# A change to a kernel

A Trainium2 kernel in raw Bass. Each change is traced through the code before it is run; then its result is given, and at the end why.

## The inputs

From the reference program:

~~~python
D_MODEL = 1024
BATCH = 1
SEQ = 512
DEPTH = 1
GRID_W = 64
CTX_LEN = 256
N_DA_HEADS = 4
DA_HEAD_DIM = 64
DA_V_DIM = 2 * DA_HEAD_DIM
QK_WIDTH = N_DA_HEADS * 2 * DA_HEAD_DIM
ATTN_WIDTH = N_DA_HEADS * DA_V_DIM
N_FOURIER_GROUPS = 4
FOURIER_GROUP_DIM = 128
FOURIER_WIDTH = N_FOURIER_GROUPS * FOURIER_GROUP_DIM
MIX_WIDTH = ATTN_WIDTH + FOURIER_WIDTH
IN_PROJ_WIDTH = 2 * QK_WIDTH + ATTN_WIDTH + FOURIER_WIDTH
ROPE_THETA = 10000.0
ROPE_AXIS_DIM = DA_HEAD_DIM // 2
Q_BLOCK = 128
N_GROUPS = 4
EXPERTS_PER_GROUP = 8
N_EXPERTS = N_GROUPS * EXPERTS_PER_GROUP
TOP_K = 2
D_EXPERT = 512
MOE_BLOCK = 128
N_MOD = 6
EPS = 1e-6
SB_HEADS = 8
SB_HEAD_DIM = 64
SB_WIDTH = SB_HEADS * SB_HEAD_DIM
SB_BLOCK = 128
GDN_HEADS = 4
GDN_HEAD_DIM = 128
GDN_WIDTH = GDN_HEADS * GDN_HEAD_DIM
GDN_CHUNK = 64
CONV_K = 4
SPLIT_SIZES = (3 * SB_WIDTH, SB_WIDTH, 3 * GDN_WIDTH, GDN_WIDTH, GDN_HEADS, GDN_HEADS, D_MODEL, D_MODEL)
_drawn_inputs = setup_inputs
def setup_inputs(seed=0):
    out = dict(first_inputs(seed))
    for name, value in second_inputs(seed + 1).items():
        if name != "x":
            out[name + "_2"] = value
    return out
def setup_inputs(seed=0):
    import zlib
    import numpy as np
    out = dict(_drawn_inputs(seed))
    spreads = {}
    factors = {'g_mix_norm': 7.408,
     'g_ffn_norm': 3.528,
     'lambda_q1': 8.0,
     'lambda_k1': 8.0,
     'lambda_k2': 36.392,
     'g_subln': 8.0,
     'b_router_group': 8.0,
     'b_router_expert': 6.302}
    for name, (base, spread) in spreads.items():
        noise = np.random.default_rng([zlib.crc32(name.encode()), seed]).standard_normal(out[name].shape)
        drawn = base * np.exp(spread * noise) if base else spread * noise
        out[name] = __import__('jax').numpy.asarray(drawn.astype(out[name].dtype))
    for name, factor in factors.items():
        out[name] = (out[name] * factor).astype(out[name].dtype)
    return out
~~~

## The kernel

This version passes the check below. Parts that the changes do not touch are left out, as marked.

~~~python
import math
from contextlib import ExitStack
import concourse.bass as bass
from concourse import mybir
import numpy as np
F32 = mybir.dt.float32
I32 = mybir.dt.int32
U32 = mybir.dt.uint32
ALU = mybir.AluOpType
ACT = mybir.ActivationFunctionType
AX = mybir.AxisListType
P = 128
D = 1024
KD = D // P
S = 512
NT = S // P
CTX = 256
NC = CTX // P
# ... lines 19 to 26 left out
NO_TOKEN = 4096
# ... lines 28 to 31 left out
CHUNK = 64
EXP_AND_LOG = 6
LAMBDA_INIT = 0.8 - 0.6 * math.exp(-0.3 * 0)
B_ADA0, B_F, B_ADA1, B_V, B_ADA2, B_Q, B_K, B_WOUT = 0, 4, 5, 9, 10, 14, 15, 16
B_MOE = 18
B_SECOND = B_MOE + 3 * NEXP
SECOND = ["q", "k", "v", "gate_s", "gk", "gv", "gq", "gate_g", "ms0", "w_branch_sb_2", "ms1", "mg0", "w_branch_gdn_2", "mg1"]
RING2 = 4
CLEARED = {"cs": 1, "qscale": 3, "qz": 5, "fill": 6, "xg": 9, "stage": 10, "wab": 11, "qs": 13, "state": 16}
BROADCAST = {"lambda": 1, "gt1": 3, "ffn": 11, "rbias": 12, "postb": 13}
def from_where(**counts):
    out, n = {}, 0
    for name, steps in counts.items():
        out[name] = n
        n += steps
    return out
# ... lines 48 to 54 stand in the diff
def count_steps(kinds):
    out = {}
    for pair in range(2):
        for lv, group in kinds:
            for p in range(2):
                for kind in group:
                    key = (kind, 2 * pair + p) + ((lv,) if lv else ())
                    out[key] = len(out) + 1
    return out
SOLVE_MM = count_steps([(0, ["grow", "kk"]), (0, ["brow", "qk"]), (0, ["k", "v"]), (0, ["u0"])]
                       + [(lv, g) for lv in range(1, 6) for g in (["y"], ["t", "u"] if lv < 5 else ["u"])]
                       + [(0, ["u", "w"])])
SOLVE_DVE = count_steps([(0, ["dec", "egl", "half"]), (0, ["mt", "intra", "qe", "u0"]), (0, ["krhs", "kdec", "vrhs"]), (0, ["t0"])]
                        + [(lv, ["t", "u"] if lv < 5 else ["u"]) for lv in range(1, 6)] + [(0, ["w"])])
STICK_PLAN = []
for _h in range(8):
# ... lines 71 to 120 left out
def program(nc, a, t, out, scratch):
    ctx = ExitStack()
    made = {}
    def sem(name):
        if name not in made:
            made[name] = ctx.enter_context(nc.semaphore(name))
        return made[name]
    with ctx:
        ring = ctx.enter_context(nc.sbuf_tensor("ring", [P, RING, BLK], F32))
        arena = ctx.enter_context(nc.sbuf_tensor("arena", [P, 28560], F32))
# ... lines 131 to 149 left out
        xc = at(4096, NT + NC, D)
# ... lines 151 to 165 left out
        wcs = at(19456, H, 2, P)
# ... lines 167 to 196 left out
        gsub = col(108)
        gsub8 = col(109)
        mhc = modc.rearrange("p q (j m) -> p j q m", j=4)
        h2 = at(4096, NT, D)
        h2T = at(13312, 2, KD, P)
# ... lines 202 to 212 left out
        tabs = at(24320, 3, ROUNDS * NEXP).bitcast(I32)
# ... lines 214 to 219 left out
        dg = rv(176, NT, 4)
        pen = rv(192, NT, 4)
        gm, gi, gs, m1, m2, i1, i2 = (rv(208 + 4 * n, NT) for n in range(7))
        d2, den2, r2, pg, pos = (rv(236 + 4 * n, NT) for n in range(5))
        wgt = col(120, 2 * NT).rearrange("p (k q) -> p k q", k=2)
# ... lines 225 to 234 left out
        rki = rv(1328, 2 * NT).bitcast(I32)
        eki = rv(1336, 2 * NT).bitcast(I32)
        lo = rv(1344, 2 * NT).bitcast(I32)
        hi = rv(1352, 2 * NT).bitcast(I32)
        slot = rv(1360, 2 * NT).bitcast(I32)
        cnt = rv(1376, NEXP)
        val = rv(1408, 2 * NT).bitcast(I32)
        fill = ROT.bitcast(I32)
        flagf = col(130)
        flag = col(131).bitcast(I32)
        xg = at(4096, 2, 512)
# ... lines 246 to 249 left out
        ye = at(8192, 2, 512)
        ixr = at(9216, 2, 1).bitcast(U32)
        ixw = at(9220, 2, 1).bitcast(U32)
# ... lines 253 to 283 left out
        colsab = col(300, 48).rearrange("p (q c h) -> p q c h", q=NT, c=3)
        bg = col(348, 16).rearrange("p (q h) -> p q h", q=NT)
        egc = col(364, 16).rearrange("p (q h) -> p q h", q=NT)
# ... lines 287 to 299 left out
        stage = at(28032, P)
# ... lines 301 to 304 left out
        prew = col(248, KD)
# ... lines 306 to 334 left out
                    yield cols(a["w_in_2"][0], COLS2[name])
                else:
                    yield a[name][0].rearrange("(k p) n -> p k n", p=P)
            for j in range(2):
                yield cols(a["w_out_2"][0], 512 * j)
        def expert_weights(e):
            one = bass.ds(e, 1)
            return (a["w_gate"][0, one].rearrange("a (k p) n -> p (a k) n", p=P),
                    a["w_up"][0, one].rearrange("a (k p) n -> p (a k) n", p=P),
                    a["w_down"][0, one].rearrange("a (k p) n -> p (a k) n", p=P))
        def oz(q):
            return rope.rearrange("p a b -> p (a b)")[:, q * P:(q + 1) * P]
        act_count = [0]
        def act_link(act, ins):
            act_count[0] += 1
            ins.then_inc(sem("act_chain"), 1)
            act.wait_ge(sem("act_chain"), act_count[0])
        def act_norm(act, n):
            act.wait_ge(sem("gss_mm"), n + 1)
            if n >= 2:
                act.wait_ge(sem("gnormed"), n - 1)
            act_link(act, nc.scalar.activation(cv[:, n % 2, :], bank(GSS[n % 3]), ACT.Ln, bias=eps))
            if n < H:
                nc.scalar.activation(cv[:, n % 2, :], cv[:, n % 2, :], ACT.Exp, scale=-0.5).then_inc(sem("gexp"), 1)
            else:
                nc.scalar.activation(cv[:, n % 2, :], cv[:, n % 2, :], ACT.Exp, scale=-0.5, bias=qscale).then_inc(sem("gexp"), 1)
        def act_prT(act, i):
            act.wait_ge(sem("pr_turned"), i + 1)
            if i >= 1:
                act.wait_ge(sem("o_mm"), i)
            nc.scalar.copy(prT.rearrange("p a b -> p (a b)"), banks(4, NKEY)).then_inc(sem("prT"), 1)
        def act_subln(act, h):
            act.wait_ge(sem("o_mm"), NT * (h + 1))
            for q in range(NT):
                act_link(act, nc.scalar.activation(oh[:, 0:P], ps[:, 6, q * P:(q + 1) * P], ACT.Square,
                                     accum_out=oss[:, q:q + 1]))
            act_link(act, nc.scalar.activation(oln, oss, ACT.Ln, scale=1.0 / P, bias=eps))
            nc.scalar.activation(orstd, oln, ACT.Exp, scale=-0.5).then_inc(sem("rms"), 1)
        @block_.sync
        def _(sp):
# ... lines 375 to 390 left out
            sp.wait_ge(sem("vector_step"), VECTOR_STEP["flag"] + 1)
            more = sp.value_load(flag[0:1, 0:1], min_val=0, max_val=1)
# ... lines 393 to 413 left out
        def _(pool):
            nc.gpsimd.memset(cs, 0.0).then_inc(sem("cleared"), 1)
            nc.gpsimd.memset(eps, EPS).then_inc(sem("cleared"), 1)
            nc.gpsimd.memset(qscale, -0.5 * math.log(P)).then_inc(sem("cleared"), 1)
# ... lines 418 to 420 left out
            for m in range(2):
                o = HD * (1 - m)
                nc.gpsimd.memset(qz[o:o + HD, :, m, :], 0.0).then_inc(sem("cleared"), 1)
# ... lines 424 to 433 left out
            pool.wait_ge(sem("mixa"), H)
            pool.wait_ge(sem("rows_in"), 96)
            flat = rowt.rearrange("p a b -> p (a b)")
            for dst, src in ((gffb, flat[0:1, 0:D]), (gfb, flat[0:1, D:2 * D])):
                nc.gpsimd.partition_broadcast(dst, src, P).then_inc(sem("broadcast"), 1)
            pool.wait_ge(sem("broadcast"), 5)
            for i, (dst, r, j) in enumerate(((gsb, 2, 0), (sh2b, 1, 2), (gt2b, 2, 2))):
                for n in range(2):
                    p0 = 32 * (j + n)
                    nc.gpsimd.partition_broadcast(dst[:, n * 512:n * 512 + 512], modr[p0:p0 + 1, r, :], P).then_inc(sem("broadcast"), 1)
                    pool.wait_ge(sem("broadcast"), 2 * i + n + 6)
            nc.gpsimd.memset(fill, NO_TOKEN).then_inc(sem("cleared"), 1)
            pool.wait_ge(sem("rows_in"), 96)
            nc.gpsimd.partition_broadcast(rbias, rbias[0:1], P).then_inc(sem("broadcast"), 1)
            pool.wait_ge(sem("cleared"), CLEARED["fill"])
# ... lines 449 to 454 stand in the diff
                                        in_=val[:, n:n + 1].bitcast(U32), in_offset=None,
                                        bounds_check=ROUNDS * CAP * NEXP - 1, oob_is_err=False).then_inc(sem("table_set"), 16)
# ... lines 457 to 468 stand in the diff
            def pick(dst, w, k, u):
                nc.gpsimd.tensor_copy(dst[:, u, :], tabs[:, w, bass.ds(k, 1)].bitcast(U32)).then_inc(sem("rows_picked"), 1)
            def gather(u):
                pool.indirect_dma_start(out=xg[:, u, :], out_offset=None, in_=scratch["h2"],
                                        in_offset=bass.IndirectOffsetOnAxis(ap=ixr[:, u, :], axis=0),
                                        bounds_check=last_read, oob_is_err=False).then_inc(sem(f"xg_in_{u}"), 16)
            def scatter(u):
                pool.indirect_dma_start(out=scratch["y"], out_offset=bass.IndirectOffsetOnAxis(ap=ixw[:, u, :], axis=0),
                                        in_=ye[:, u, :], in_offset=None,
                                        bounds_check=last_write, oob_is_err=False).then_inc(sem(f"ye_out_{u}"), 16)
            for u in range(2):
                pick(ixr, 1, u, u)
                pool.wait_ge(sem("rows_picked"), u + 1)
                gather(u)
                scatter(u)
            with pool.Fori(0, NEXP // 2) as i:
                for u in range(2):
                    pool.wait_ge(sem("xg_turned"), 2 * i + (u + 1))
                    pool.wait_ge(sem(f"xg_in_{u}"), 16 * i + 16)
                    pool.wait_ge(sem("vector_step"), VECTOR_STEP["row_numbers"] + 1)
# ... lines 489 to 493 left out
                    pool.wait_ge(sem("vector_step"), VECTOR_STEP["row_numbers"] + 1)
                    pick(ixw, 2, 2 * i + u, u)
                    pool.wait_ge(sem("rows_picked"), 4 * i + (2 * u + 4))
                    pool.wait_ge(sem("ye"), 2 * i + (u + 2))
# ... lines 498 to 502 left out
            more = pool.value_load(flag[0:1, 0:1], min_val=0, max_val=1)
            with pool.If(more > 0):
                with pool.Fori(1, ROUNDS) as r:
                    with pool.Fori(0, NEXP) as e:
                        n = NEXP * r + e - NEXP
                        pick(ixr, 1, r * NEXP + e, 0)
                        pick(ixw, 2, r * NEXP + e, 0)
# ... lines 510 to 516 left out
                        pool.wait_ge(sem("vector_step"), VECTOR_STEP["row_numbers"] + 1)
# ... lines 518 to 521 left out
            nc.gpsimd.memset(wab, 0.0).then_inc(sem("cleared"), 1)
            pool.wait_ge(sem("x3"), NT)
            for m in range(2):
                o = HD * (1 - m)
                pool.wait_ge(sem("cleared"), CLEARED["qs"] - 2 + m)
                nc.gpsimd.memset(qs.rearrange("p (c m) n -> p c m n", m=2)[o:o + HD, :, m, :], 0.0).then_inc(sem("cleared"), 1)
# ... lines 528 to 530 left out
            pool.wait_ge(sem("cleared"), CLEARED["qs"])
# ... lines 532 to 554 left out
            nc.gpsimd.memset(state, 0.0).then_inc(sem("cleared"), 1)
            nc.gpsimd.memset(vE, 0.0).then_inc(sem("cleared"), 1)
            nc.gpsimd.memset(vO, 0.0).then_inc(sem("cleared"), 1)
# ... lines 558 to 560 left out
        def _(act):
# ... lines 562 to 565 left out
            act.wait_ge(sem("vector_step"), VECTOR_STEP["modr_zero"] + 1)
# ... lines 567 to 574 left out
            nc.scalar.activation(ce, c2.rearrange("p m k -> p (m k)"), ACT.Exp, scale=-1.0).then_inc(sem("small_exp"), 1)
            act.wait_ge(sem("block_in_0"), 16)
            act.dma_start(xc[:, 0:NT, :], a["x"][0].rearrange("(q p) n -> p q n", p=P)).then_inc(sem("x_in"), 16)
            act.dma_start(xc[:, NT:NT + NC, :], a["ctx"][0].rearrange("(q p) n -> p q n", p=P)).then_inc(sem("ctx_in"), 16)
            for n in range(NT + NC):
                act.wait_ge(sem("x_in" if n < NT else "ctx_in"), 16)
                act_link(act, nc.scalar.activation(banks(6, D), xc[:, n, :], ACT.Square, accum_out=ss[:, n:n + 1]))
            act.wait_ge(sem("cleared"), CLEARED["qscale"])
            act_link(act, nc.scalar.activation(lnss, ss, ACT.Ln, scale=1.0 / D, bias=eps))
            nc.scalar.activation(rstd, lnss, ACT.Exp, scale=-0.5).then_inc(sem("rms"), 1)
            act.dma_start(rope, t["rope"]).then_inc(sem("more_tables_in"), 16)
            act.dma_start(gsub, a["g_subln"].rearrange("o d -> d o")).then_inc(sem("more_tables_in"), 16)
            act.dma_start(dft_seq, t["dft_seq"]).then_inc(sem("more_tables_in"), 16)
            act.wait_ge(sem("vector_step"), VECTOR_STEP["gains"] + 2)
# ... lines 589 to 592 left out
            act.wait_ge(sem("vector_step"), VECTOR_STEP["lambda_sums"] + 2)
            nc.scalar.activation(lame, lams, ACT.Exp).then_inc(sem("small_exp"), 1)
# ... lines 595 to 620 left out
            for h in range(H):
                for q in range(NT):
                    i = h * NT + q
                    for m in range(2):
# ... lines 625 to 627 left out
                        nc.scalar.activation(ex[:, i % 2, m, :], banks(2 * m, NKEY), ACT.Exp, bias=nmax[:, m:m + 1],
# ... lines 629 to 644 left out
            def turn_inputs(q):
                act.wait_ge(sem("h2"), q + 1)
                act.dma_start(scratch["h2"].rearrange("(q p c) n -> q p (c n)", q=NT, c=2)[q], h2[:, q, :]).then_inc(sem("h2_out"), 16)
                for z in range(2):
                    act.wait_ge(sem("h2_turned"), 2 * q + z + 1)
                    nc.scalar.copy(h2T[:, q % 2, 4 * z:4 * z + 4, :], bank(4 + z).rearrange("p (k n) -> p k n", k=4)).then_inc(sem("h2T"), 1)
            for q in range(NT):
# ... lines 652 to 656 left out
                nc.scalar.activation(rstd[:, q:q + 1], lnss[:, q:q + 1], ACT.Exp, scale=-0.5).then_inc(sem("rms"), 1)
            turn_inputs(NT - 1)
            act.wait_ge(sem("router_diff"), 1)
            nc.scalar.activation(dg, dg, ACT.Exp).then_inc(sem("small_exp"), 1)
            act.wait_ge(sem("router_diff"), 2)
            nc.scalar.activation(d2, d2, ACT.Exp).then_inc(sem("small_exp"), 1)
            act.wait_ge(sem("cleared"), CLEARED["stage"])
            act.wait_ge(sem("tensor_step"), TENSOR_STEP["ranks_mm"] + 1)
            act.dma_start(sq2, t["squares"][:, 6:15, :]).then_inc(sem("sq2_in"), 16)
            act.dma_start(stage[0:48, :], a["conv_w_2"][0].rearrange("i (c p) -> (i c) p", p=P)).then_inc(sem("columns_in"), 16)
            act.dma_start(stage[48:56, :], a["pre_norm_w_2"].rearrange("o (k p) -> (o k) p", p=P)).then_inc(sem("columns_in"), 16)
# ... lines 668 to 670 left out
            for name in ("ye", "more_ye", "more_done"):
                act.sem_inc(sem(name), 1)
            with act.Fori(0, NEXP // 2) as i:
                for u in range(2):
                    act.wait_ge(sem("blocks_used"), 6 * i + (B_MOE + 3 * u + 1))
                    nc.scalar.activation(ge[:, 0, :], bank(2, 256), ACT.Exp, scale=-1.0).then_inc(sem("gate_exp"), 1)
            more = act.value_load(flag[0:1, 0:1], min_val=0, max_val=1)
            with act.If(more > 0):
                with act.Fori(0, (ROUNDS - 1) * NEXP) as n:
                    act.wait_ge(sem("more_gate"), n + 1)
                    nc.scalar.activation(ge[:, 0, :], bank(2, 256), ACT.Exp, scale=-1.0).then_inc(sem("gate_exp"), 1)
            for kind, q in NORMS:
# ... lines 683 to 686 left out
                nc.scalar.activation(out_[:, q:q + 1], logs[:, q:q + 1], ACT.Exp, scale=-0.5).then_inc(sem("rms"), 1)
            act.wait_ge(sem("cleared"), CLEARED["wab"])
# ... lines 689 to 696 left out
            for k in range(KD):
                act.wait_ge(sem("h3_turned"), k + 1)
                act.wait_ge(sem("vector_step"), VECTOR_STEP["prew"] + 1)
                nc.scalar.activation(h3T[:, k, :], bank(k % 4), ACT.Copy, scale=prew[:, k:k + 1]).then_inc(sem("h3T"), 1)
            def rows_ab(act):
                act.wait_ge(sem("columns_in"), 80)
                nc.scalar.activation(nea[0:4], alog[0:4], ACT.Exp).then_inc(sem("small_exp"), 1)
                act.wait_ge(sem("vector_step"), VECTOR_STEP["dt_abs"] + 1)
                act_link(act, nc.scalar.activation(trow2[0:4], trow2[0:4], ACT.Exp, scale=-1.0))
                nc.scalar.activation(trow2[0:4], trow2[0:4], ACT.Ln, bias=ONES[0:4, 0:1]).then_inc(sem("small_exp"), 1)
                act.wait_ge(sem("vector_step"), VECTOR_STEP["rows_zero"] + 1)
                nc.scalar.activation(trow[32:36], ps[32:36, 0, :], ACT.Exp, scale=-1.0).then_inc(sem("small_exp"), 1)
                act.wait_ge(sem("vector_step"), VECTOR_STEP["to_last"] + 1)
                nc.scalar.activation(rows[64:68], trow[0:4], ACT.Exp).then_inc(sem("rows"), 1)
            act.wait_ge(sem("cleared"), CLEARED["qs"])
# ... lines 712 to 722 left out
            def act_z(h):
                for n, kb in enumerate(reversed(range(NT))):
                    act.wait_ge(sem("stick_mm"), 4 * h + n + 1)
                    act_link(act, nc.scalar.activation(ezz[kb], bank(kb, S - kb * P), ACT.Abs))
                    act_link(act, nc.scalar.activation(ezz[kb], ezz[kb], ACT.Exp, scale=-1.0))
                    nc.scalar.activation(ezz[kb], ezz[kb], ACT.Ln, bias=ONES[:, 0:1]).then_inc(sem("stick_ln"), 1)
            def act_suffix(h):
                if h:
                    act.wait_ge(sem("stick_o"), h)
                for n, kb in enumerate(reversed(range(NT))):
                    act.wait_ge(sem("stick_sum"), 4 * h + n + 1)
                    nc.scalar.activation(azz[kb], bank(kb, S - kb * P), ACT.Exp).then_inc(sem("stick_probs"), 1)
            def act_fill(f):
# ... lines 736 to 741 left out
                if f >= 2:
                    act.wait_ge(sem("silu_done"), f - 1)
                nc.scalar.activation(cv[:, f % 2, :], src, ACT.Exp, scale=-1.0).then_inc(sem("silu_exp"), 1)
            for what, n in STICK_PLAN:
                if what == "z":
                    act_z(n)
                elif what == "suffix":
                    act_suffix(n)
                elif what == "fill":
                    act_fill(n)
            def act_merge(f):
                if f % 4 < 3:
                    act.wait_ge(sem("merge_mm"), f + 1 - (f + 1) // 4)
                else:
                    act.wait_ge(sem("blocks_used"), B_SECOND + (9, 11)[f // 4])
                act_link(act, nc.scalar.activation(merged[:, f, :], bank(4 + 2 * (f % 2)), ACT.Exp, scale=-1.0))
                act_link(act, nc.scalar.activation(merged[:, f, :], merged[:, f, :], ACT.Ln, bias=ONES[:, 0:1]))
                nc.scalar.activation(merged[:, f, :], merged[:, f, :], ACT.Exp, scale=-1.0).then_inc(sem("merge_exp"), 1)
# ... lines 760 to 767 stand in the diff
                if n >= 2:
                    act.wait_ge(sem("gss_mm"), n - 1)
                nc.scalar.activation(cu[:, n % 2, :], src, ACT.Square).then_inc(sem("gsq"), 1)
                if n >= 1:
# ... lines 772 to 777 stand in the diff
                    act.wait_ge(sem("solve_mm"), SOLVE_MM["grow", h])
                    if pair:
                        act.wait_ge(sem("solve_dve"), SOLVE_DVE["qe", h - 2])
                    nc.scalar.activation(egrow[:, p, :], bank(2 * p), ACT.Exp).then_inc(sem("egrow"), 1)
                    act.wait_ge(sem("solve_dve"), SOLVE_DVE["dec", h])
                    d_ = dec[:, p, :, :].rearrange("p a b -> p (a b)")
                    nc.scalar.activation(d_, d_, ACT.Exp).then_inc(sem("dec_exp"), 1)
                for n in range(4):
                    merge_at("solve", pair, n)
                for lv in range(1, 6):
                    for p in range(2):
                        n = (5 * pair + lv - 1) * 2 + p
                        act.wait_ge(sem("solve_mm"), SOLVE_MM["y", 2 * pair + p, lv])
                        if lv > 1:
                            act.wait_ge(sem("solve_mm"), SOLVE_MM["u", 2 * pair + p, lv - 1])
                        nc.scalar.copy(Yl[:, p, :, :].rearrange("p a b -> p (a b)"), bank(2 * p + 1)).then_inc(sem("yl"), 1)
# ... lines 794 to 806 left out
            nc.scalar.activation(ors2, oln2, ACT.Exp, scale=-0.5).then_inc(sem("rms"), 1)
            act.wait_ge(sem("og_turned"), H)
            act.dma_start(prow[0:1, :], a["post_norm_w_2"]).then_inc(sem("prow_in"), 16)
            for n in range(KD, 2 * KD):
# ... lines 811 to 817 left out
                nc.scalar.activation(sig[:, n % 2, 0, :], bank(2 * (f % 4)), ACT.Exp, scale=-1.0).then_inc(sem("merge_exp"), 1)
            act.wait_ge(sem("merged"), KD)
            for q in range(NT):
# ... lines 821 to 823 left out
                nc.scalar.activation(frs[:, q:q + 1], fln[:, q:q + 1], ACT.Exp, scale=-0.5).then_inc(sem("rms"), 1)
        @block_.tensor
        def _(pe):
# ... lines 827 to 839 left out
            pe.wait_ge(sem("vector_step"), VECTOR_STEP["silu_c"] + 1)
# ... lines 841 to 849 left out
            pe.wait_ge(sem("vector_step"), VECTOR_STEP["normed"] + NT + NC)
            pe.wait_ge(sem("vector_step"), VECTOR_STEP["wcs"] + 2)
            for k in range(KD):
# ... lines 853 to 859 left out
                for n in range(NC):
# ... lines 861 to 872 left out
            for n in range(2 * NT):
                if n >= 2:
                    pe.wait_ge(sem("fcs"), n - 1)
                for g in range(2):
                    gg = 2 * (n % 2) + g
                    mm = pe.matmul(ps[:, 4 + n % 2, g * 256:(g + 1) * 256], fT[:, gg, n // 2 * P:(n // 2 + 1) * P],
                                   wcs[:, gg, :, :].rearrange("p a b -> p (a b)"), start=True, stop=True)
# ... lines 880 to 883 left out
            for n in range(KT):
                if n >= 2:
                    pe.wait_ge(sem("v"), n - 1)
                src, o = (hcT, n) if n < NC else (hT, n - NC)
# ... lines 888 to 892 left out
            pe.wait_ge(sem("more_tables_in"), 48)
# ... lines 894 to 902 left out
            pe.wait_ge(sem("more_tables_in"), 48)
# ... lines 904 to 928 left out
            pe.wait_ge(sem("cleared"), CLEARED["qz"])
# ... lines 930 to 973 left out
            def route(q):
# ... lines 975 to 977 left out
                for z in range(2):
                    if q:
                        pe.wait_ge(sem("h2T"), 2 * q + z - 1)
# ... lines 981 to 983 left out
                pe.wait_ge(sem("h2T"), 2 * q + 2)
                for k in range(KD):
                    mm = pe.matmul(ps[:, 6, q * 36:q * 36 + 36], h2T[:, q % 2, k, :], wr[:, k, :], start=k == 0, stop=k == KD - 1)
# ... lines 987 to 1000 left out
            pe.wait_ge(sem("vector_step"), VECTOR_STEP["chosen"] + 1)
# ... lines 1002 to 1004 left out
            def turn_rows(u):
                for k in range(4):
                    mm = pe.transpose(ps[:, u, k * P:(k + 1) * P], xg[:, u, k * P:(k + 1) * P], IDENT)
# ... lines 1008 to 1025 left out
            pe.wait_ge(sem("vector_step"), VECTOR_STEP["slots"] + 1)
            pe.wait_ge(sem("xg_in_0"), 16)
            turn_rows(0)
            with pe.Fori(0, NEXP // 2) as i:
                for u in range(2):
# ... lines 1031 to 1041 left out
                    pe.wait_ge(sem("ye"), 2 * i + (u + 1))
                    down(ring[:, 3 * u + 2, :].rearrange("p (k n) -> p k n", k=4), "blocks_used")
            more = pe.value_load(flag[0:1, 0:1], min_val=0, max_val=1)
# ... lines 1045 to 1062 left out
            pe.wait_ge(sem("cleared"), CLEARED["stage"])
            pe.transpose(ps[:, 7, 0:P], stage, IDENT).then_inc(sem("tensor_step"), 1)
# ... lines 1065 to 1081 left out
            for n in range(12):
                if n == 8:
                    pe.wait_ge(sem("wab_in"), 32)
                    pe.wait_ge(sem("cleared"), CLEARED["wab"])
# ... lines 1086 to 1100 left out
                    pe.wait_ge(sem("fill_out"), f - 2)
# ... lines 1102 to 1128 left out
            pe.wait_ge(sem("cleared"), CLEARED["qs"])
# ... lines 1130 to 1145 left out
                        pe.wait_ge(sem("fill_out"), 20)
# ... lines 1147 to 1166 left out
                pe.matmul(bank(GSS[n % 3]), ONES, cu[:, n % 2, :], start=True, stop=True).then_inc(sem("gss_mm"), 1)
                merge_at("norm", n)
            pe.wait_ge(sem("gnormed"), 2 * H)
            for pair in range(H // 2):
                for p in range(2):
# ... lines 1172 to 1175 left out
                    else:
                        pe.wait_ge(sem("colsab"), 2)
# ... lines 1178 to 1247 left out
            pe.wait_ge(sem("cleared"), CLEARED["state"])
# ... lines 1249 to 1313 left out
        def _(dve):
            count = [0]
            def link(ins):
                count[0] += 1
                ins.then_inc(sem("dve_chain"), 1)
                dve.wait_ge(sem("dve_chain"), count[0])
            nc.vector.memset(modr, 0.0).then_inc(sem("vector_step"), 1)
            dve.wait_ge(sem("small_exp"), SMALL_EXP["c_exp"] + 1)
            link(nc.vector.tensor_scalar(cden, ce, 1.0, None, ALU.add))
            link(nc.vector.reciprocal(ce, cden))
            dve.wait_ge(sem("cleared"), CLEARED["cs"])
            dve.wait_ge(sem("c_in"), 32)
            nc.vector.tensor_tensor(cs[:, :, 0:2].rearrange("p k m -> p m k"), c2, ce.rearrange("p (m k) -> p m k", m=2), ALU.mult)\
                .then_inc(sem("vector_step"), 1)
            dve.wait_ge(sem("rms"), RMS["rstd"] + 1)
            for n in range(NT + NC):
                nc.vector.tensor_scalar(xc[:, n, :], xc[:, n, :], rstd[:, n:n + 1], None, ALU.mult).then_inc(sem("vector_step"), 1)
# ... lines 1331 to 1334 left out
            link(nc.vector.tensor_copy(modc.rearrange("p a b -> p (a b)"), bank(1)))
            for m in range(2):
                nc.vector.scalar_tensor_tensor(out=gain[:, m, :].rearrange("p (j q) -> p j q", j=2), in0=mhc[:, 2:4, :, m], scalar=1.0,
                                               in1=mhc[:, 0:2, :, 2], op0=ALU.add, op1=ALU.mult).then_inc(sem("vector_step"), 1)
            dve.wait_ge(sem("tensor_step"), TENSOR_STEP["wcs_mm"] + 1)
            for z in range(2):
                nc.vector.tensor_copy(wcs[:, :, z, :], bank(2 + z).rearrange("p (g d) -> p g d", g=H)).then_inc(sem("vector_step"), 1)
            dve.wait_ge(sem("vector_step"), VECTOR_STEP["gains"] + 2)
            for k in range(KD):
                dve.wait_ge(sem("x_turned"), k + 1)
                nc.vector.tensor_scalar(hT[:, k, :], bank(2 + k % 3), gain[:, 0, k:k + 1], mhc[:, k // 4, k % 4, 0:1],
                                        ALU.mult, ALU.add).then_inc(sem("hT"), 1)
            dve.wait_ge(sem("broadcast"), BROADCAST["lambda"])
            for n in range(2):
                nc.vector.tensor_tensor_reduce(lamp[:, n, :], lamb[:, 2 * n, :], lamb[:, 2 * n + 1, :], 1.0, 0.0, ALU.mult, ALU.add,
                                               lams[:, n:n + 1]).then_inc(sem("vector_step"), 1)
# ... lines 1351 to 1358 stand in the diff
                else:
                    dve.wait_ge(sem("blocks_used"), B_F + 1)
                nc.vector.tensor_copy(fT[:, g, :], bank(g % 2)).then_inc(sem("fT"), 1)
            for r, blk in ((1, B_ADA1), (2, B_ADA2)):
                dve.wait_ge(sem("blocks_used"), blk + 4)
                nc.vector.tensor_tensor(modr[:, r, :], bank(5 + r), modr[:, r, :], ALU.add).then_inc(sem("mod_rows"), 1)
            for g in range(H):
                dve.wait_ge(sem("mixf_mm"), g + 1)
                nc.vector.tensor_copy(mix_fou[:, g, :], bank(2 + g % 2)).then_inc(sem("mixf"), 1)
            for n in range(2 * H):
                dve.wait_ge(sem("qraw"), n + 1)
                dve.wait_ge(sem("more_tables_in"), 48)
                nc.vector.tensor_tensor(qcos, qraw[:, n % 2, :], rope[:, 0, :], ALU.mult).then_inc(sem("qcos"), 1)
                dve.wait_ge(sem("rotary_mm"), n + 1)
                link(nc.vector.tensor_tensor(bank(2 + n % 2), bank(2 + n % 2), rope[:, 1, :], ALU.mult))
                if n < H:
                    for m in range(2):
                        o = slice(HD * m, HD * (m + 1))
                        last = nc.vector.tensor_tensor(qz[o, n, m, :], ps[o, 2 + n % 2, :], qcos[o, :], ALU.add)
                        last.then_inc(sem("rotary_q"), 1)
                else:
# ... lines 1380 to 1385 stand in the diff
                    if i >= 1:
                        dve.wait_ge(sem("exps"), 2 * (i - 1) + m + 1)
                    nc.vector.tensor_reduce(nmax[:, m:m + 1], banks(2 * m, NKEY), AX.X, ALU.max, negate=True).then_inc(sem("score_max"), 1)
            def scales(i):
                dve.wait_ge(sem("exps"), 2 * i + 2)
                if i >= 1:
                    dve.wait_ge(sem("map1_scaled"), i)
                link(nc.vector.reciprocal(rz, zsum[:, 2 * (i % 2):2 * (i % 2) + 2]))
                nc.vector.tensor_tensor(rz[:, 1:2], rz[:, 1:2], lam, ALU.mult).then_inc(sem("pr_scales"), 1)
            def combine(i):
                dve.wait_ge(sem("map1_scaled"), i + 1)
                nc.vector.scalar_tensor_tensor(out=ex[:, i % 2, 0, :], in0=ex[:, i % 2, 0, :], scalar=rz[:, 0:1],
                                               in1=ex[:, i % 2, 1, :], op0=ALU.mult, op1=ALU.add).then_inc(sem("weights"), 1)
                dve.wait_ge(sem("weights"), i + 1)
            def norm_o(h):
                dve.wait_ge(sem("rms"), RMS["orstd"] + h + 1)
# ... lines 1402 to 1406 left out
            def mix_o(h):
                dve.wait_ge(sem("o_turned"), h + 1)
                nc.vector.tensor_scalar(mix_att[:, h, :], bank(7), gsub8, None, ALU.mult).then_inc(sem("mixa"), 1)
# ... lines 1410 to 1453 left out
            link(nc.vector.tensor_reduce(gm, G, AX.X, ALU.max))
            tt(dg, G, over(gm, NGRP), ALU.subtract).then_inc(sem("router_diff"), 1)
            link(tt(ogr, G, over(gm, NGRP), ALU.is_equal))
            link(nc.vector.scalar_tensor_tensor(out=cg, in0=ogr, scalar=-99.0, in1=grp_no, op0=ALU.mult, op1=ALU.add))
            link(nc.vector.tensor_reduce(gi, cg, AX.X, ALU.min))
            link(tt(ogr, cg, over(gi, NGRP), ALU.is_equal))
            link(nc.vector.tensor_scalar(pen, ogr, -1.0, 1e30, ALU.add, ALU.mult))
            link(tt(Em.rearrange("p q (g e) -> p q g e", g=NGRP), E_.rearrange("p q (g e) -> p q g e", g=NGRP), over(pen, EPG), ALU.add))
            for O, m in ((O1, m1), (O2, m2)):
                link(nc.vector.tensor_reduce(m, Em, AX.X, ALU.max))
                link(tt(O, Em, over(m, NEXP), ALU.is_equal))
                link(nc.vector.scalar_tensor_tensor(out=Ec, in0=O, scalar=-99.0, in1=exp_no, op0=ALU.mult, op1=ALU.add))
                link(nc.vector.tensor_reduce(i1, Ec, AX.X, ALU.min))
                link(tt(O, Ec, over(i1, NEXP), ALU.is_equal))
                if O is O1:
                    link(nc.vector.scalar_tensor_tensor(out=Em, in0=O1, scalar=-3e30, in1=Em, op0=ALU.mult, op1=ALU.add))
            link(tt(As, O1, O2, ALU.add))
            link(nc.vector.memset(pre[:, 0, :], 0.0))
# ... lines 1472 to 1486 stand in the diff
                link(tt(tmpR, Rk, O, ALU.mult))
                link(nc.vector.tensor_reduce(rk[:, k, :], tmpR, AX.X, ALU.add))
                link(tt(tmpR, exp_no, O, ALU.mult))
                link(nc.vector.tensor_reduce(ek[:, k, :], tmpR, AX.X, ALU.add))
            link(nc.vector.tensor_copy(rki, rk.rearrange("p a b -> p (a b)")))
            link(nc.vector.tensor_copy(eki, ek.rearrange("p a b -> p (a b)")))
            link(nc.vector.tensor_scalar(lo, rki, CAP - 1, 8, ALU.bitwise_and, ALU.logical_shift_left))
# ... lines 1494 to 1503 stand in the diff
            link(tt(tabs[:, 1, :], tabs[:, 1, :], half, ALU.bitwise_or))
            link(nc.vector.tensor_scalar(tabs[:, 2, :], tabs[:, 0, :], 1, None, ALU.logical_shift_left))
            tt(tabs[:, 2, :], tabs[:, 2, :], half, ALU.bitwise_or).then_inc(sem("vector_step"), 1)
            def rows_out(u):
                nc.vector.tensor_copy(xeT[:, u, :, :].rearrange("p a b -> p (a b)"), bank(u)).then_inc(sem("xeT"), 1)
            def hidden(u, chain):
                nc.vector.tensor_scalar(ge[:, 1, :], ge[:, 0, :], 1.0, None, ALU.add).then_inc(sem("silu_steps"), 1)
                dve.wait_ge(sem("silu_steps"), chain + 1)
                nc.vector.reciprocal(ge[:, 2, :], ge[:, 1, :]).then_inc(sem("silu_steps"), 1)
                dve.wait_ge(sem("silu_steps"), chain + 2)
                nc.vector.tensor_tensor(ge[:, 3, :], ge[:, 2, :], bank(2, 256), ALU.mult).then_inc(sem("silu_steps"), 1)
                dve.wait_ge(sem("silu_steps"), chain + 3)
            def hidden_out(u):
                nc.vector.tensor_tensor(he[:, u, :], ge[:, 3, :], bank(3, 256), ALU.mult).then_inc(sem("hidden"), 1)
            def hidden_turned(u):
                nc.vector.tensor_copy(heT.rearrange("p a b -> p (a b)"), bank(4, 256)).then_inc(sem("heT"), 1)
            def result(u, signal):
                tt(ye[:, u, :], bank(6), gt2s, ALU.mult).then_inc(sem(signal), 1)
# ... lines 1522 to 1526 left out
            with dve.Fori(0, NEXP // 2) as i:
                for u in range(2):
# ... lines 1529 to 1538 left out
                    result(u, "ye")
            more = dve.value_load(flag[0:1, 0:1], min_val=0, max_val=1)
# ... lines 1541 to 1559 left out
            for q in range(NT):
                dve.wait_ge(sem(f"y_in_{q // 2}"), 32)
                y0, y1 = ygo[:, q, 0, :], ygo[:, q, 1, :]
                link(nc.vector.scalar_tensor_tensor(out=x1[:, q, :], in0=y0, scalar=wgt[:, 0, q:q + 1], in1=x1[:, q, :], op0=ALU.mult, op1=ALU.add))
                nc.vector.scalar_tensor_tensor(out=x1[:, q, :], in0=y1, scalar=wgt[:, 1, q:q + 1], in1=x1[:, q, :], op0=ALU.mult, op1=ALU.add)\
# ... lines 1565 to 1573 left out
            nc.vector.tensor_copy(small[:, 200:256], ps[:, 7, 0:56]).then_inc(sem("vector_step"), 1)
# ... lines 1575 to 1579 left out
            def silu_end(f):
# ... lines 1581 to 1583 left out
                link(nc.vector.reciprocal(x_, x_))
                if f < 4:
                    tt(osb[:, f, :], bank(5 + f % 3), x_, ALU.mult).then_inc(sem("fill_out"), 1)
                    dve.wait_ge(sem("fill_out"), f + 1)
                elif f >= 16:
                    tt(gg[:, f - 16, :], bank(5 + f % 3), x_, ALU.mult).then_inc(sem("fill_out"), 1)
                    dve.wait_ge(sem("fill_out"), f + 1)
# ... lines 1591 to 1593 left out
                nc.vector.memset(tick, 0.0).then_inc(sem("silu_done"), 1)
                dve.wait_ge(sem("silu_done"), f + 1)
# ... lines 1596 to 1612 left out
                    ins.then_inc(sem("fill_out"), 1)
                    dve.wait_ge(sem("fill_out"), f + 1)
# ... lines 1615 to 1621 left out
            nc.vector.memset(rows, 0.0).then_inc(sem("vector_step"), 1)
# ... lines 1623 to 1627 left out
            nc.vector.scalar_tensor_tensor(out=trow2[0:4], in0=trow[0:4], scalar=-1.0, in1=trow[0:4], op0=ALU.mult, op1=ALU.max).then_inc(sem("vector_step"), 1)
            dve.wait_ge(sem("small_exp"), SMALL_EXP["dt_ln"] + 1)
            dve.wait_ge(sem("small_exp"), SMALL_EXP["alog_exp"] + 1)
# ... lines 1631 to 1634 left out
            dve.wait_ge(sem("small_exp"), SMALL_EXP["beta_exp"] + 1)
            link(nc.vector.tensor_scalar(trow[32:36], trow[32:36], 1.0, None, ALU.add))
            nc.vector.reciprocal(rows[32:36], trow[32:36]).then_inc(sem("rows"), 1)
            chunked = rows[0:4].rearrange("p (c n) -> p c n", n=CHUNK)
            tt(trow[0:4].rearrange("p (c n) -> p c n", n=CHUNK), chunked[:, :, CHUNK - 1:CHUNK].to_broadcast([4, S // CHUNK, CHUNK]),
               chunked, ALU.subtract).then_inc(sem("vector_step"), 1)
            for what, n in STICK_PLAN:
                if what == "z":
                    dve_z(n)
                elif what == "fill":
                    dve_fill(n)
                elif what == "attend":
                    dve_attend(n)
            silu_end(19)
            def dve_merge(f):
                dve.wait_ge(sem("merge_exp"), f + 1)
                tt(merged[:, f, :], merged[:, f, :], bank(5 + 2 * (f % 2)), ALU.mult).then_inc(sem("merge_out"), 1)
            def merge_at(*point):
                if point in MERGE_AT and MERGE_AT[point] % 3 == 2:
# ... lines 1654 to 1668 stand in the diff
                return x.to_broadcast([P, NT, P])
            for pair in range(H // 2):
                for p in range(2):
                    h = 2 * pair + p
                    dve.wait_ge(sem("solve_mm"), SOLVE_MM["grow", h])
                    dve.wait_ge(sem("egrow"), h + 1)
                    for q in range(NT):
                        ins = nc.vector.tensor_scalar(dec[:, p, q, :], ps[:, 2 * p, q * P:(q + 1) * P], colsab[:, q, 0, h:h + 1], 0.0,
                                                      ALU.subtract, ALU.min)
                    ins.then_inc(sem("solve_dve"), 1)
                    nc.vector.tensor_copy(egl[:, h, :], egrow[:, p, CHUNK - 1:S:CHUNK]).then_inc(sem("solve_dve"), 1)
                    dve.wait_ge(sem("dec"), h + 1)
                    dve.wait_ge(sem("solve_mm"), SOLVE_MM["kk", h])
                    tt(MT[:, p, :, :], tiles(bank(2 * p + 1)), dec[:, p, :, :], ALU.mult).then_inc(sem("solve_dve"), 1)
                merge_at("solve", pair, 0)
                for p in range(2):
# ... lines 1685 to 1696 left out
                for p in range(2):
                    h = 2 * pair + p
                    dve.wait_ge(sem("solve_mm"), SOLVE_MM["k", h])
                    tt(rhs[:, p, :, P:2 * P], tiles(bank(2 * p)), by_row(bg[:, :, h:h + 1]), ALU.mult).then_inc(sem("solve_dve"), 1)
                    tt(tiles(gk[:, h, :]), tiles(bank(2 * p)), by_row(colsab[:, :, 2, h:h + 1]), ALU.mult).then_inc(sem("solve_dve"), 1)
                    dve.wait_ge(sem("solve_mm"), SOLVE_MM["v", h])
                    tt(rhs[:, p, :, 0:P], tiles(bank(2 * p + 1)), by_row(colsab[:, :, 1, h:h + 1]), ALU.mult).then_inc(sem("solve_dve"), 1)
# ... lines 1704 to 1708 left out
                for lv in range(1, 6):
                    for p in range(2):
                        h = 2 * pair + p
                        if lv < 5:
                            dve.wait_ge(sem("solve_dve"), SOLVE_DVE[("t0", h) if lv == 1 else ("t", h, lv - 1)])
                            dve.wait_ge(sem("solve_mm"), SOLVE_MM["t", h, lv])
                            tt(Tm[:, p, :, :], Tm[:, p, :, :], tiles(bank(2 * p)), ALU.subtract).then_inc(sem("solve_dve"), 1)
# ... lines 1716 to 1718 left out
                        tt(Um[:, p, :, :], Um[:, p, :, :], tiles(bank(2 * p + 1)), ALU.subtract).then_inc(sem("solve_dve"), 1)
# ... lines 1720 to 1723 left out
            def square_sums(q):
                dve.wait_ge(sem("og"), 2 * q + 2)
                link(tt(ogs, og[:, q, :], og[:, q, :], ALU.mult))
                nc.vector.tensor_reduce(oss2[:, 4 * q:4 * q + 4], ogs.rearrange("p (h n) -> p h n", h=H), AX.X, ALU.add).then_inc(sem("oss2"), 1)
                dve.wait_ge(sem("oss2"), q + 1)
            dve.wait_ge(sem("cleared"), CLEARED["state"])
            for c in range(S // CHUNK):
# ... lines 1731 to 1734 left out
                tt(vp[o].rearrange("p (h n) -> p h n", h=H), gv[o].rearrange("p h (q n) -> p h q n", q=NT)[:, :, c // 2, :],
                   ps[o, 0, :].rearrange("p (h n) -> p h n", h=H), ALU.subtract).then_inc(sem("chunk_new"), 1)
# ... lines 1737 to 1755 left out
            for n in range(KD, 2 * KD):
# ... lines 1757 to 1760 left out
                link(nc.vector.reciprocal(s1, s1))
# ... lines 1762 to 1775 left out
def kernel(**inputs):
# ... lines 1777 to 1788 left out
    scratch = {
        "h2": nc.dram_tensor("experts_inputs", (2 * S, D // 2), F32, kind="Internal").ap(),
        "y": nc.dram_tensor("experts_results", (4 * S, D // 2), F32, kind="Internal").ap(),
        "table": nc.dram_tensor("slots", (CAP * ROUNDS * NEXP, 1), U32, kind="Internal").ap(),
# ... lines 1793 to 1796 left out
~~~

## The check

Each version is built for the chip and then run in the instruction-level simulator with its race detector on. The run must end, and the outputs must be finite and agree with the reference within bounds. A version can fail by a data race, a semaphore race, a deadlock, NaN or inf, wrong values, a read of memory that it has not written, or a refusal by the build. The simulator fills memory that was never written with NaN and refuses most reads of bytes that still belong to an earlier tile.

## Change 1, to the kernel above

~~~diff
--- before.py
+++ after.py
@@ -48,7 +48,7 @@
 RMS = from_where(rstd=1, orstd=H, rstd1=NT, rstd2=2 * NT, ors2=1, frs=NT)
 SMALL_EXP = from_where(c_exp=1, lambda_exp=1, router_exp=2, alog_exp=1, dt_ln=1, beta_exp=1, egc=1)
 TENSOR_STEP = from_where(mod_turned=1, wcs_mm=1, logits=1, ranks_mm=1, stage_turned=1, ab_mm=1, rows_turned=1)
-VECTOR_STEP = from_where(modr_zero=1, silu_c=1, normed=NT + NC, gains=2, wcs=2, lambda_sums=2, chosen=1, flag=1, slots=1, row_numbers=1, prew=1, rows_zero=1, dt_abs=1, to_last=1)
+VECTOR_STEP = from_where(modr_zero=1, silu_c=1, normed=NT + NC, gains=2, wcs=2, lambda_sums=2, chosen=1, slots=1, flag=1, row_numbers=1, prew=1, rows_zero=1, dt_abs=1, to_last=1)
 NORMS = [("final", 0), ("final", 1), ("second", 0), ("final", 2), ("second", 1), ("final", 3), ("second", 2), ("second", 3)]
 def at_norm(kind, q):
     return NORMS.index((kind, q)) + 1
@@ -449,6 +449,13 @@
             table = scratch["table"]
             pool.dma_start(table.rearrange("(p n) o -> p (n o)", p=P), fill.bitcast(U32)).then_inc(sem("table_empty"), 16)
             pool.wait_ge(sem("table_empty"), 16)
+            pool.wait_ge(sem("h2_out"), 16 * NT)
+            pool.wait_ge(sem("h2T"), 2 * NT)
+            nc.gpsimd.memset(xg, 0.0).then_inc(sem("cleared"), 1)
+            nc.gpsimd.memset(ye, 0.0).then_inc(sem("cleared"), 1)
+            nc.gpsimd.memset(ixw.bitcast(I32), NO_TOKEN).then_inc(sem("cleared"), 1)
+            nc.gpsimd.memset(stage, 0.0).then_inc(sem("cleared"), 1)
+            pool.wait_ge(sem("cleared"), CLEARED["xg"])
             pool.wait_ge(sem("vector_step"), VECTOR_STEP["slots"] + 1)
             for n in range(2 * NT):
                 pool.indirect_dma_start(out=table, out_offset=bass.IndirectOffsetOnAxis(ap=slot[:, n:n + 1].bitcast(U32), axis=0),
@@ -457,12 +464,6 @@
             pool.wait_ge(sem("table_set"), 32 * NT)
             for n in range(2):
                 pool.dma_start(tabs[64 * n:64 * n + 64, 0, :].bitcast(U32), table.rearrange("(p n) o -> p (n o)", p=CAP)).then_inc(sem("table_in"), 16)
-            pool.wait_ge(sem("h2_out"), 16 * NT)
-            nc.gpsimd.memset(xg, 0.0).then_inc(sem("cleared"), 1)
-            nc.gpsimd.memset(ye, 0.0).then_inc(sem("cleared"), 1)
-            nc.gpsimd.memset(ixw.bitcast(I32), NO_TOKEN).then_inc(sem("cleared"), 1)
-            nc.gpsimd.memset(stage, 0.0).then_inc(sem("cleared"), 1)
-            pool.wait_ge(sem("cleared"), CLEARED["xg"])
             pool.wait_ge(sem("vector_step"), VECTOR_STEP["row_numbers"] + 1)
             last_read = pool.to_reg(2 * S - 1)
             last_write = pool.to_reg(4 * S - 1)
@@ -760,8 +761,6 @@
             def merge_at(*point):
                 if point in MERGE_AT and MERGE_AT[point] % 3 == 2:
                     act_merge(MERGE_AT[point] // 3)
-            act.wait_ge(sem("colsab"), 1)
-            nc.scalar.activation(egc, colsab[:, :, 0, :], ACT.Exp).then_inc(sem("small_exp"), 1)
             for n in range(2 * H):
                 src = (gk, gq)[n // H][:, n % H, :]
                 act.wait_ge(sem("silu_done"), 16)
@@ -772,6 +771,8 @@
                     act_norm(act, n - 1)
                 merge_at("norm", n)
             act_norm(act, 2 * H - 1)
+            act.wait_ge(sem("colsab"), 1)
+            nc.scalar.activation(egc, colsab[:, :, 0, :], ACT.Exp).then_inc(sem("small_exp"), 1)
             for pair in range(H // 2):
                 for p in range(2):
                     h = 2 * pair + p
@@ -1351,8 +1352,6 @@
             dve.wait_ge(sem("small_exp"), SMALL_EXP["lambda_exp"] + 1)
             link(nc.vector.tensor_tensor(lam, lame[:, 1:2], lame[:, 0:1], ALU.subtract))
             link(nc.vector.tensor_scalar(lam, lam, -LAMBDA_INIT, None, ALU.add))
-            dve.wait_ge(sem("more_tables_in"), 48)
-            link(nc.vector.tensor_scalar(gsub8, gsub, 1.0 - LAMBDA_INIT, None, ALU.mult))
             for g in range(H):
                 if g < H - 1:
                     dve.wait_ge(sem("f_mm"), g + 1)
@@ -1380,6 +1379,8 @@
                     last = nc.vector.tensor_tensor(kT[:, n - H, CTX:NKEY], bank(2 + n % 2), qcos, ALU.add)
                     last.then_inc(sem("rotary_q"), 1)
                 dve.wait_ge(sem("rotary_q"), 2 * (n + 1) if n < H else 2 * H + n + 1 - H)
+            dve.wait_ge(sem("more_tables_in"), 48)
+            link(nc.vector.tensor_scalar(gsub8, gsub, 1.0 - LAMBDA_INIT, None, ALU.mult))
             def maxima(i):
                 for m in range(2):
                     dve.wait_ge(sem("scores"), 2 * i + m + 1)
@@ -1472,15 +1473,6 @@
             for q in range(NT):
                 link(tt(pre[:, q + 1, :], pre[:, q, :], As[:, q, :], ALU.add))
             nc.vector.memset(i2, 0.0).then_inc(sem("vector_step"), 1)
-            dve.wait_ge(sem("small_exp"), SMALL_EXP["router_exp"] + 1)
-            link(nc.vector.tensor_reduce(gs, dg, AX.X, ALU.add))
-            link(nc.vector.reciprocal(pg, gs))
-            tt(d2, m2, m1, ALU.subtract).then_inc(sem("router_diff"), 1)
-            dve.wait_ge(sem("small_exp"), SMALL_EXP["router_exp"] + 2)
-            link(nc.vector.tensor_scalar(den2, d2, 1.0, None, ALU.add))
-            link(nc.vector.reciprocal(r2, den2))
-            link(tt(wgt[:, 0, :], pg, r2, ALU.mult))
-            link(tt(wgt[:, 1, :], wgt[:, 0, :], d2, ALU.mult))
             dve.wait_ge(sem("tensor_step"), TENSOR_STEP["ranks_mm"] + 1)
             link(nc.vector.tensor_copy(Rk, bank(0, P).rearrange("p (q e) -> p q e", q=NT)))
             for k, O in enumerate((O1, O2)):
@@ -1494,10 +1486,19 @@
             link(nc.vector.tensor_scalar(hi, rki, 6, 5, ALU.logical_shift_right, ALU.logical_shift_left))
             link(tt(lo, lo, hi, ALU.bitwise_or))
             link(nc.vector.tensor_copy(val, rcon[:, 2, 0:2 * NT]))
+            tt(slot, lo, eki, ALU.bitwise_or).then_inc(sem("vector_step"), 1)
             link(nc.vector.reduce_max(flagf, bank(1, NEXP), AX.X))
             link(nc.vector.tensor_scalar(flagf, flagf, float(CAP), None, ALU.is_gt))
             nc.vector.tensor_copy(flag, flagf).then_inc(sem("vector_step"), 1)
-            tt(slot, lo, eki, ALU.bitwise_or).then_inc(sem("vector_step"), 1)
+            dve.wait_ge(sem("small_exp"), SMALL_EXP["router_exp"] + 1)
+            link(nc.vector.tensor_reduce(gs, dg, AX.X, ALU.add))
+            link(nc.vector.reciprocal(pg, gs))
+            tt(d2, m2, m1, ALU.subtract).then_inc(sem("router_diff"), 1)
+            dve.wait_ge(sem("small_exp"), SMALL_EXP["router_exp"] + 2)
+            link(nc.vector.tensor_scalar(den2, d2, 1.0, None, ALU.add))
+            link(nc.vector.reciprocal(r2, den2))
+            link(tt(wgt[:, 0, :], pg, r2, ALU.mult))
+            link(tt(wgt[:, 1, :], wgt[:, 0, :], d2, ALU.mult))
             dve.wait_ge(sem("table_in"), 32)
             half = rcon[:, 3, 0:1].bitcast(I32).to_broadcast([P, ROUNDS * NEXP])
             link(nc.vector.tensor_scalar(tabs[:, 1, :], tabs[:, 0, :], -2, None, ALU.bitwise_and))
@@ -1654,15 +1655,15 @@
                     dve_merge(MERGE_AT[point] // 3)
             dve.wait_ge(sem("tensor_step"), TENSOR_STEP["rows_turned"] + 1)
             nc.vector.tensor_copy(colsab, bank(1).rearrange("p (q c w) -> p q c w", q=NT, w=32)[:, :, 0:3, 0:H]).then_inc(sem("colsab"), 1)
-            dve.wait_ge(sem("colsab"), 1)
-            dve.wait_ge(sem("small_exp"), SMALL_EXP["egc"] + 1)
-            tt(bg, egc, colsab[:, :, 1, :], ALU.mult).then_inc(sem("colsab"), 1)
-            dve.wait_ge(sem("colsab"), 2)
             for n in range(2 * H):
                 dve.wait_ge(sem("gexp"), n + 1)
                 g_ = (gk, gq)[n // H][:, n % H, :]
                 tt(g_, g_, cv[:, n % 2, :], ALU.mult).then_inc(sem("gnormed"), 1)
                 merge_at("norm", n)
+            dve.wait_ge(sem("colsab"), 1)
+            dve.wait_ge(sem("small_exp"), SMALL_EXP["egc"] + 1)
+            tt(bg, egc, colsab[:, :, 1, :], ALU.mult).then_inc(sem("colsab"), 1)
+            dve.wait_ge(sem("colsab"), 2)
             def tiles(x):
                 return x.rearrange("p (q n) -> p q n", q=NT)
             def by_row(x):
~~~

### Trace

1. Hunks, in order.
   - `VECTOR_STEP`: `slots` is now numbered before `flag`.
   - Pool: `h2_out` wait, `xg`/`ye`/`ixw`/`stage` memsets and the `cleared` wait move ahead of the `slots` wait; an `h2T` wait is added.
   - Scalar: `egc` Exp and its `colsab` wait move behind the norms.
   - Vector: `gsub8` moves behind the rotary loop.
   - Vector: the nine router-weight lines move behind `slot` and `flag`; `slot` is produced before `flag`.
   - Vector: `bg` and its waits move behind the norm loop.

2. Do increments match the renumbering? `tt(slot, lo, eki, ...)` increments `vector_step`, then `tensor_copy(flag, flagf)` does. Each constant names its own producer, and all increments come from one in-order queue. Sync waits `VECTOR_STEP["flag"] + 1` before its load. The later numbers keep their values.

3. `slots + 1` no longer covers `flag` or the bank 1 read in `reduce_max(flagf, bank(1, NEXP))`. Can TensorE overwrite bank 1, or load `flag`, too early? It waits `slots + 1`, then `xg_in_0` ≥ 16 before `turn_rows(0)`. That count comes from `gather(0)`, issued after Pool waits `row_numbers + 1`, a value beyond the `flag` increment. Bank 0 was read by the `Rk` copy before `slot`. Both the bank and TensorE's flag load are ordered through Pool. Pool's own load stands behind the same wait. Scalar loads after `blocks_used` from expert work, and Vector after expert work consuming TensorE results.

4. Pool memsets: `xg` is 4096..5120, inside `h2` 4096..8192. The last readers of `h2` are Scalar's DMAs and TensorE's turns. `h2_out` ≥ 16*4 = 64 means all four DMAs landed. `h2T` ≥ 8 means all eight copies, each after its `h2_turned` wait, are done. So `h2` is dead: the added wait replaces what `slots` used to imply. `ye` is 8192..9216, `ixr`/`ixw` follow it, outside `h2`.

5. Could `ye`, `ixw` or `stage` (28032..28160) cover live router data, now that they are cleared before `slot` exists? `val` at `rv(1408, ...)` and the other `rv` fields would matter, but the definition of `rv` and some arena names are left out. The printed fields show no overlap; this remains unproved either way.

6. Counts on `cleared`: `fill` is 6, then `xg` 7, `ye` 8, `ixw` 9, `stage` 10. `CLEARED["xg"]` = 9 and `CLEARED["stage"]` = 10 still match.

7. Deadlock round the router? Pool waits `h2T` 8, which Scalar finishes in `turn_inputs(NT - 1)` before its `router_diff` waits. Vector gives `router_diff` 1 early, then `slot`, `flag`, then waits `router_exp + 1`; Scalar has done `dg`. Vector gives 2, Scalar exponentiates `d2`, and only then waits for `stage`. No cycle. The moved lines read `dg`, `m1`, `m2`; printed offsets 176..192, 220..228 and `d2` 236 are distinct from `rki` and onward at 1328. The fields at the left-out lines are not visible. `wgt` is a `col`, read at the combine much later behind links.

8. Scalar's `sq2` and `columns_in` DMAs can now start while Vector still forms `wgt`, since `stage` is cleared earlier. `ranks_mm` is still waited for. The address of `sq2` is left out; nothing printed conflicts. `stage` itself is written by Pool before `cleared` 10.

9. `gsub8`: `gsub` is loaded under `more_tables_in` ≥ 48, waited again at the new place. First reader is `mix_o`, after the linked write on the same engine.

10. `egc`: Scalar runs all eight norms, then waits `colsab` 1; Vector copies `colsab` before its norm loop, so norms need nothing of `egc`. Vector then waits `egc`, writes `bg`, and gives `colsab` 2, which TensorE awaits in the solve. `act_norm(7)` needs `gnormed` 6, obtainable. `egc` is still the last `small_exp` count. No cycle.

11. The removed Scalar wait also held back the first `gsq`, thus the first `gss_mm`. Could `bank(GSS[n % 3])` be bank 1 while Vector copies `colsab` out of it? That would be a PSUM conflict. `GSS` is left out. Merge takes banks 4..7, so three of 0..3 are likely, and a looked-up list rather than a sum fits a gap; bank 1 being excluded is plausible but not printed.

12. Weighing: all printed counts and orders close. The riskiest new access is the early clear of `xg` over `h2`, closed by `pool.wait_ge(sem("h2T"), 2 * NT)` with the `h2_out` wait. What remains are a possible race on bank 1 and on hidden arena overlaps, neither shown by a line. The forecast is a pass.

Verdict before the run: it passes the check (chance of passing: 70 in 100).

### Result

The version failed with a data race.

~~~text
RaceCondition: Single-core race (core 0)
WRITE(arena) without proper synchronization with prior op READ(arena) which is DVE instruction #677, but this WRITE is only synchronized with DVE instructions through #674.
Prior Instruction I-5637 : DVE TensorTensor wait:S[dve_chain]>=193 out=[dt.float32@ring_set+19456:[[24576, 128], [1, 512]]] in=[dt.float32@ps_set+2560:[[4096, 128], [1, 512]], dt.float32@arena_set+14336:[[28560, 128], [1, 512]]] op=AluOpType.mult  update:S[fill_out]++1
Current Instruction I-1565 : ACT Activation wait:S[gss_mm]>=1 out=[dt.float32@arena_set+14336:[[28560, 128], [1, 512]]] in=[dt.float32@ps_set+1024:[[4096, 128], [1, 512]], dt.float32@arena_set+28224:[[28560, 128], [1, 1]], 1, 0] func=ActivationFunctionType.Ln  update:S[act_chain]++1
~~~

## Trying a fix

DVE #677 multiplies bank 5 (`ps_set+2560`) by arena 14336, `cv[:, 0, :]`, and gives `fill_out`: the product in `silu_end(18)`, since 5 + 18 % 3 is 5. ACT's Ln of `act_norm(0)` overwrites that half after `gss_mm` >= 1 and is ordered only through DVE #674. `act_fill(19)` waited `silu_done` 18, which ends with `silu_end(17)`, and the norm loop asks only 16. The deleted `act.wait_ge(sem("colsab"), 1)` ahead of that loop had covered both last fills, because Vector copies `colsab` after `silu_end(19)`. A repair must order `cv[:, 0]` after its last fill. `silu_done` 20 would likely do so, but the colsab wait also closes step 11's open bank 1 question. The Exp of `egc` can stay late.

~~~diff
--- before.py
+++ after.py
@@ -762,4 +762,5 @@
                 if point in MERGE_AT and MERGE_AT[point] % 3 == 2:
                     act_merge(MERGE_AT[point] // 3)
+            act.wait_ge(sem("colsab"), 1)
             for n in range(2 * H):
                 src = (gk, gq)[n // H][:, n % H, :]
@@ -772,5 +773,4 @@
                 merge_at("norm", n)
             act_norm(act, 2 * H - 1)
-            act.wait_ge(sem("colsab"), 1)
             nc.scalar.activation(egc, colsab[:, :, 0, :], ACT.Exp).then_inc(sem("small_exp"), 1)
             for pair in range(H // 2):
~~~

Vector waits for `fill_out` 20 in `silu_end(19)` before it copies `colsab`, so `colsab` 1 orders both halves of `cv` and the read of bank 1 before the norms. No count changes. Vector gives `colsab` 1 before it waits for any `gexp`, so no cycle forms. The moved `egc` and `bg` run later than the reported race and could still hide a fault, but their printed waits close. A pass is likely. Chance of passing: 90 in 100.

The patched version passed the check.

The run confirms that the race is gone and that no other fault showed in simulation; the patched version was not run on a chip. It cures the fault with more order than the reported pair needs: the removed wait is back, so the first Squares, which do not write `cv`, again stay behind the `colsab` copy. A count on `silu_done` inside `act_norm`, 19 for n = 0 and 20 for n = 1, would be narrower; it would not order the first norms behind the read of bank 1.

## Why change 1 failed

The rule is the race detector's: a write must be ordered after the last read of the same bytes, and an earlier count from the reading engine does not cover a later instruction. The moved wait had protected these lines. The Trainium skill's architecture overview calls unsynchronised concurrent access to one memory a real hazard, so a chip could multiply by overwritten data (not run).

The trace in hindsight. Step 10 is true in what it says but stopped short: "Scalar runs all eight norms, then waits `colsab` 1 ... so norms need nothing of `egc`". It asked only whether the moved value was needed and whether a cycle arose, not what else the wait had ordered. Step 11 did see that the wait "also held back the first `gsq`", but tested only PSUM banks.

The printed code showed the reuse: `act_fill` and `act_norm` both write `cv[:, ... % 2, :]`, and `if n >= 2:` leaves n = 0 without a wait on that slot's last reader. The lines of `silu_end` that say what `x_` is are left out; that Vector reads `cv` there is shown by the message's address.

Step 12's "all printed counts and orders close" is therefore false, and so is its list of what remains, which lacks `cv`. Step 11's bank 1 doubt was not the reported pair. The patched version orders that bank as well, so its pass does not tell whether the doubt was justified.

To carry over. When a wait moves later on an engine, list every buffer that the instructions it used to precede, and those on other engines that wait for them, read or overwrite. Then count whether the remaining waits reach the last conflicting access to each slot, above all for first trips that a guard such as `if n >= 2` skips.
